# A change to a kernel

A Trainium2 kernel in raw Bass. Each change is traced through the code before it is run; then its result is given, and at the end why.

## The inputs

From the reference program:

~~~python
D_MODEL = 1024
BATCH = 1
SEQ = 256
DEPTH = 2
RET_HEADS = 4
RET_DK = 256
RET_DV = 512
RET_CHUNK = 128
MLA_HEADS = 8
MLA_NOPE = 128
MLA_ROPE = 64
MLA_V = 128
MLA_Q_RANK = 256
MLA_KV_RANK = 256
ATTN_Q_BLOCK = 128
MOBA_HEADS = 16
MOBA_DH = D_MODEL // MOBA_HEADS
MOBA_BLOCK = 256
MOBA_TOPK = 3
MOBA_Q_CHUNK = 32
ROPE_THETA = 10000.0
LN_EPS = 1e-5
RMS_EPS = 1e-6
NEG = -1e30
DN_ALPHA = (2.0 * DEPTH) ** 0.25
DN_BETA = (8.0 * DEPTH) ** -0.25
N_EVEN = (DEPTH + 1) // 2
N_ODD = DEPTH // 2
RET_W = RET_HEADS * RET_DV
MLA_W = MLA_HEADS * MLA_V
MOBA_W = MOBA_HEADS * MOBA_DH
EVEN_SPLITS = (RET_HEADS * RET_DK, RET_HEADS * RET_DK, RET_W, RET_W,
               MLA_Q_RANK, MLA_KV_RANK, MLA_ROPE, MLA_W)
EVEN_IN = sum(EVEN_SPLITS)
ODD_SPLITS = (MOBA_W, MOBA_W, MOBA_W, MOBA_W)
ODD_IN = sum(ODD_SPLITS)
DEPTH_2 = 1
CHUNK = 64
ATT_HEADS = 8
ATT_HEAD_DIM = 64
ATT_WIDTH = ATT_HEADS * ATT_HEAD_DIM
N_PREV_CHUNKS = 8
BAND_CHUNKS = N_PREV_CHUNKS + 1
SSD_CONV = 4
def setup_inputs(seed=0):
    out = dict(first_inputs(seed))
    for name, value in second_inputs(seed + 1).items():
        if name != "x":
            out[name + "_2"] = value
    return out
def setup_inputs(seed=0):
    import zlib
    import numpy as np
    out = dict(_drawn_inputs(seed))
    spreads = {}
    factors = {'q_norm_even': 8.0, 'kv_norm_even': 8.0, 'rel_bias_2': 8.0, 'conv_b_2': 6.454}
    for name, (base, spread) in spreads.items():
        noise = np.random.default_rng([zlib.crc32(name.encode()), seed]).standard_normal(out[name].shape)
        drawn = base * np.exp(spread * noise) if base else spread * noise
        out[name] = __import__('jax').numpy.asarray(drawn.astype(out[name].dtype))
    for name, factor in factors.items():
        out[name] = (out[name] * factor).astype(out[name].dtype)
    return out
~~~

## The kernel

This version passes the check below. Parts that the changes do not touch are left out, as marked.

~~~python
from contextlib import ExitStack
import numpy as np
import concourse.bass as bass
from concourse import mybir
F32 = mybir.dt.float32
F32R = mybir.dt.float32r
I32 = mybir.dt.int32
ALU = mybir.AluOpType
ACT = mybir.ActivationFunctionType
AX = mybir.AxisListType.X
P = 128
S = 256
# ... lines 13 to 22 left out
MOBA_HEADS, DH = 16, 64
BAND_HEADS = 8
SSD_HEADS, SSD_P, SSD_N, SSD_G = 16, 64, 128, 2
CONV_DIM = 1536
CONV_TILES = CONV_DIM // P
TAPS = 4
REL_CLIP = 256
# ... lines 30 to 33 left out
C_ID, C_TRI, C_ONES, C_MASK = 0, 128, 256, 384
# ... lines 35 to 43 left out
HALF = 1024
# ... lines 45 to 90 left out
class Piece:
    def __init__(self, chunk, src, nk, k0, cols, order=None, rows=0):
        self.chunk, self.src, self.nk, self.k0, self.cols = chunk, src, nk, k0, cols
# ... lines 94 to 112 left out
def plan(w):
# ... lines 114 to 120 left out
    def load(c, ap, k0, nk, c0, cols=NCOL, order=None, acts_k0=None, src=None, width=None):
        p = Piece(c, src if src is not None else rows(ap, k0, nk, c0, cols), nk,
# ... lines 123 to 130 left out
    def step(*s):
        steps.append(s)
# ... lines 133 to 142 left out
    for n in range(4):
        c = chunk("tok", "x", NCOL, "copy_tok", dst=("R1", 2048, n * NCOL))
# ... lines 145 to 169 left out
    for n in range(2):
        c = chunk("feat", "x", NCOL, "silu_feat", dst=("R1", n * 1024))
# ... lines 172 to 180 left out
    load(c_pe, None, 0, 2, 0, src=[uq[:, k, :, NOPE:NOPE + ROPE] for k in range(2)], acts_k0=0)
    step("epi", c_pe)
    for n in range(2):
        c = chunk("feat", "ranks", NCOL, "copy_feat", dst=("R3", n * 1024))
        load(c, None, 0, 2, 0, src=[uq[:, k, 4 * n:4 * n + 4, 0:NOPE] for k in range(2)], acts_k0=0)
# ... lines 186 to 189 left out
        load(c, None, 0, 2, 0, src=[ukv[:, k, 4 * n:4 * n + 4, 0:NOPE] for k in range(2)], acts_k0=2)
        step("epi", c)
    def mla_values(n):
        c = chunk("tok", "ranks", NCOL, "copy_tok", dst=("R1", 1024, 2048 + n * NCOL))
        load(c, None, 0, 2, 0, src=[ukv[:, k, 4 * n:4 * n + 4, NOPE:] for k in range(2)], acts_k0=2)
# ... lines 195 to 208 left out
    def pipeline(first, count, per_unit, between):
        assert max(between) <= count + LAG + 1
        def values_at(m):
            return m + LAG + 2 if per_unit == 2 and m + LAG + 2 < count else m + LAG + 1
        after = []
        for n in range(count + LAG + 2):
# ... lines 215 to 238 left out
            for f in between.get(n, ()):
# ... lines 240 to 246 left out
    between = {0: [lambda: mla_values(1)]}
    between.update({n: [out_piece[n - 1]] for n in range(1, 9)})
    for n, f in enumerate(by_halves(out_piece[8]) + by_halves(out_piece[9]), 9):
        between[n] = [f]
    pipeline(0, MLA_HEADS, 1, between)
# ... lines 252 to 264 left out
    def moba_part(part, n):
# ... lines 266 to 269 left out
        if part == 2:
            return halves_of(lambda: chunk("tok", "x", NCOL, "copy_tok", dst=("R1", 1024, n * NCOL)), w["w_in_odd"], c0)
        return halves_of(lambda: chunk("feat", "x", NCOL, "silu_feat", dst=("R1", 2048 + n * 1024)), w["w_in_odd"], c0)
# ... lines 273 to 279 left out
    first.home, second.home = "R3", "R1"
# ... lines 281 to 331 left out
    between = {n: [f] for n, f in enumerate(whole_ones + half_ones)}
    between[3].insert(0, lambda: rope_of(0, 1))
    between[6].insert(0, lambda: rope_of(1, 1))
    for n, m in ((13, 0), (15, 1)):
        for i, f in enumerate(by_halves(lambda m=m: moba_out(0, m, 4))):
            between[n + i] = [f]
    between[16] += [last_pieces, lambda: step("wide_first", rows_pieces["v"])]
    between[17] = [lambda: first_of_last("sides", 2)]
    between[18] = [lambda: step("wide_hi", rows_pieces["v"])]
    between[19] = [lambda: first_of_last("out", 1)]
    pipeline(8, MOBA_HEADS, 2, between)
# ... lines 343 to 351 left out
    step("rows_of", (rows_pieces["v"], 0, 0, 8))
    step("mix_turn", 1)
    step("rows_of", (rows_pieces["v"], 1, 0, 8))
    step("epi", rows_pieces["v"].chunk)
    step("rows_of", (rows_pieces["dt"], 1, 0, 8))
    step("mix_end", rows_pieces["dt"].n + 2)
    c_dt = rows_pieces["dt"].chunk
    step("dt_copy", c_dt)
    for n in range(3):
        c = chunk("feat", "x", NCOL, "conv_in", dst=4 * n)
# ... lines 362 to 367 stand in the diff
            step("epi", c_dt)
            step("softplus", 0)
        load(c, w["w_in_2"], 4, 4, SX + n * NCOL)
        step("epi", c)
        if n:
# ... lines 373 to 378 stand in the diff
    parts = []
    for n in range(2):
        parts += halves_of(lambda n=n: chunk("tok", "x", NCOL, "silu_tok", dst=("zb", 1024, n * NCOL)), w["w_in_2"], SZ + n * NCOL)
    for n in range(2):
        parts += halves_of(lambda n=n: chunk("feat", "x", NCOL, "copy_feat", dst=("R3", n * 1024)), w["w_in_2"], SQ + n * NCOL)
    def second_v():
        c = chunk("tok", "x", NCOL // 2, "copy_tok", dst=("R3", NCOL, 2048 + NCOL // 2))
        load(c, w["w_in_2"], 0, 8, SV + NCOL // 2, NCOL // 2)
        c.pieces[0].full = True
        step("epi", c)
# ... lines 389 to 400 stand in the diff
        for st in sts:
            step(*st)
        two()
        if ("ssd_gate", 0) in sts:
            step("ssd_scale", 0)
    ys3 = []
    def second_out(k0, n, nk=4):
        if len(ys3) <= n:
            ys3.append(chunk("tok", "cat2", NCOL, "add", n=n))
        load(ys3[n], w["w_out_2"], k0, nk, n * NCOL)
    between = {}
    for n, k0, m in ((0, 4, 0), (2, 4, 1), (4, 8, 0), (6, 8, 1)):
        for i, f in enumerate(by_halves(lambda k0=k0, m=m: second_out(k0, m))):
            between[n + i] = [f]
    for n, m in ((8, 0), (9, 1)):
        between[n] = [lambda m=m: second_out(0, m, 2)]
    between[11] = [lambda: second_out(2, 0, 1)]
    pipeline(24, BAND_HEADS, 2, between)
# ... lines 419 to 447 left out
def build(nc, w, out):
# ... lines 449 to 476 left out
    with ExitStack() as ctx:
        def sb(name, shape, dt=F32):
            return ctx.enter_context(nc.sbuf_tensor(name, shape, dt))
        def sem(name):
            return ctx.enter_context(nc.semaphore(name))
# ... lines 482 to 489 left out
        with nc.sbuf_tensor("b_hi", [P, 2 * HALF], F32R) as b_hi, nc.sbuf_tensor("b_lo", [P, 2 * HALF], F32R) as b_lo:
            pass
        R1 = sb("R1", [P, 4096])
        R2 = sb("R2", [P, 4096])
        with nc.sbuf_tensor("v_hi", [P, 2 * HALF], F32R) as v_hi, nc.sbuf_tensor("v_lo", [P, 2 * HALF], F32R) as v_lo:
# ... lines 495 to 499 left out
        turned = sb("turned", [P, TURNED, 3 * P])
        gated = sb("gated", [P, 2, S])
        half_neg_t = sb("half_neg", [P, 1])
        ssd_c = sb("ssd_c", [P, 10, 2 * SSD_HEADS])
        dt_sel = sb("dt_sel", [P, SSD_HEADS])
        conv_c = cst[:, C_CONV:C_CONV + 60].rearrange("p (a k) -> p a k", a=5)
        stats = sb("stats", [P, 64])
        r_row = sb("r_row", [P, S])[:, :]
        soft = sb("soft", [P, PROBS, 2, 2])
# ... lines 509 to 514 stand in the diff
        acc = ctx.enter_context(nc.psum_tensor("acc", [P, 4, 2, 512], F32))
        aux = acc[:, 2:4].rearrange("p a b n -> p (a b) n")
        ident = cst[:, C_ID:C_ID + P]
        tri = cst[:, C_TRI:C_TRI + P]
        ones = cst[:, C_ONES:C_ONES + P]
        causal = cst[:, C_MASK:C_MASK + 3 * P]
        decay = tmp[:, 0:RET_HEADS * 3 * P].rearrange("p (h n) -> p h n", h=RET_HEADS)
        region = {"R1": R1, "R2": R2, "R3": R3, "zb": zb}
        ln_g_col, ln_b_col = cst[:, C_LNG:C_LNG + 16], cst[:, C_LNB:C_LNB + 16]
        mix_col, mlp_col = cst[:, C_MIX:C_MIX + 8], cst[:, C_MLP:C_MLP + 8]
# ... lines 525 to 528 left out
        x_T = R1[:, 2048:4096].rearrange("p (k s) -> p k s", k=KD)
        early = probs.rearrange("p a n -> p (a n)")[:, 2 * 3 * P:]
        acts = {"x": (x_hi, x_lo), "ranks": (cat_hi[:, 20:24], cat_lo[:, 20:24]), "cat": (cat_hi, cat_lo),
                "cat2": (cat2_hi, cat2_lo), "ff": (cat2_hi, cat2_lo)}
        q_pe = R2[:, 0:1024].rearrange("p (g s) -> p g s", g=4)
        k_pe = R2[:, 1024:1280].rearrange("p (g s) -> p g s", g=1)
        bias = zb[:, 2048:4096].rearrange("p (h n) -> p h n", h=BAND_HEADS)
        conv_in = R2[:, 0:CONV_TILES * (S + 3)].rearrange("p (c s) -> p c s", c=CONV_TILES)
        conv_out = R1[:, 0:CONV_TILES * S].rearrange("p (c s) -> p c s", c=CONV_TILES)
        conv_acc = [aux[:, 2 * (n % 2):2 * (n % 2) + 2, :].rearrange("p b (f s) -> p (b f) s", f=2) for n in range(3)]
        b_T, c_T = conv_out[:, 8:10], conv_out[:, 10:12]
        x_dt = R2[:, 0:2048].rearrange("p (b h n) -> p b h n", b=2, h=SSD_HEADS)
        y_ssd = R2[:, 2048:4096].rearrange("p (b h n) -> p b h n", b=2, h=SSD_HEADS)
# ... lines 542 to 551 stand in the diff
                 "out_landed", "hi_half", "hi_ready", "lo_ready", "lo_ready_pool", "lo_first", "piece_half", "piece_used", "acc_read_act",
                 "acc_read_dve", "angles_ready", "trig_ready", "x_hi_ready", "x_lo_ready", "x_lo_odd", "rope_cos", "rope_sin", "rope_ready",
                 "rot_ready", "tanh_ready", "ret_scored", "ret_decayed", "ret_summed", "ret_centred", "ret_var",
                 "ret_rstd", "ret_scaled", "ret_turned", "ret_hi", "ret_lo", "squares_ready", "squares_summed",
                 "mean_square", "rank_rstd", "diag_ready", "ranks_spread", "ranks_scaled", "ranks_hi", "ranks_lo", "scores_ready",
                 "negmax_ready", "exp_ready", "probs_ready", "probs_turned", "turned_copied", "values_ready",
                 "out_read", "cat_hi_ready", "cat_lo_ready", "var_ready", "rstd_ready", "normed_turned",
                 "rows_var", "rows_rstd", "rows_half", "rows_done", "rows_turned", "rows_hi", "rows_lo", "normed_hi", "normed_lo", "pool_own", "dve_own", "act_own", "pe_own",
                 "conv_first", "conv_read", "conv_tanh", "dt_copied", "dt_summed", "dt_exp_in", "dt_exp", "dt_ln_in", "dt_ln", "a_ready", "cum_turned", "cum_stored", "cums_ready",
                 "seg_rows", "seg_exp", "m_ready", "silu_ready", "far_ready", "far_read", "cb_ready", "cb_read", "xs_turned", "xs_read", "y_near",
                 "y_far_ready", "y_read", "edge_ready", "edge_exp", "y_gated", "y_sq", "y_rstd", "relu_ready", "ff_hi", "ff_lo",
                 "tokens_used", "tokens_summed", "last_squared", "gain_ready", "first_scaled", "half_ready", "cols_set", "pad_ready", "final_ready",
                 "wide_first", "mix_used", "mix_var", "mix_rstd", "mix_row", "mix_squared", "mix_mean", "mix_r", "mix_diag", "mix_spread", "mix_half", "row_scale", "mix_turned", "mix_hi", "mix_lo")
        sems = {n: sem(n) for n in names}
        def due(name, value):
            return sems[name], value
        block = ctx.enter_context(nc.Block())
# ... lines 569 to 576 left out
            def wait(self):
                self.eng.wait_ge(sems[self.last[0]], self.last[1])
# ... lines 579 to 585 left out
        def room_of(p):
            if p.home == "R3":
                return v_hi[:, :], v_lo[:, :]
            if p.home == "R1":
# ... lines 590 to 645 left out
        n_spread = [p.n for p in pieces if p.order == "spread"]
# ... lines 647 to 693 left out
        for at, p in enumerate(loading):
            p.slot = at % RAW_SLOTS
            p.slot_before = loading[at - RAW_SLOTS] if at >= RAW_SLOTS else None
            srcs = p.src if isinstance(p.src, list) else [p.src]
            if p.n < 2:
                srcs = [p.src[:, 0:2], p.src[:, 2:4]]
# ... lines 700 to 712 left out
        waiting = {at for at, (s0, s1) in enumerate(zip(steps, steps[1:])) if s0[0] in ("piece", "rest") and s1[0] in ("scores", "ssd_cb", "ssd_last", "ssd_turn")}
        scale_at = [s[0] for s in steps].index("ssd_scale")
        waiting.add(max(at for at in range(scale_at) if steps[at][0] == "rest"))
# ... lines 716 to 746 left out
        def epi_dst(c):
            i = c.info["dst"]
            if c.layout == "tok":
                r, width, c0 = i
                if r == "R1" and width == 2048:
                    return R1[:, :].rearrange("p (t n) -> p t n", t=T)[:, :, c0:c0 + NCOL]
# ... lines 753 to 760 left out
        def _(sp):
# ... lines 762 to 770 left out
            for p in loading:
# ... lines 772 to 792 left out
                for i, src in enumerate(p.srcs):
                    dst = raw[:, p.slot, i * per:(i + 1) * per]
                    if len(src.shape) == 3:
                        dst = dst.rearrange("p (a b) -> p a b", a=src.shape[1])
                    if n < 2 and i:
                        if n == 0:
                            load_x_T(1)
                        sp.dma_start(dst, src).then_inc(sems[f"raw_rest{n}"], 16)
                        continue
                    sp.dma_start(dst, src).then_inc(raw_landed[p.slot], 16)
# ... lines 803 to 811 left out
        def _(pe):
# ... lines 813 to 844 left out
            def keep_busy(bank, count):
                for _ in range(count):
                    ins = pe.matmul(bank[:, 0:S], ident, cst[:, 0:S], start=True, stop=True)
# ... lines 848 to 1023 left out
            def mix_turn(t):
                if t:
                    keep_busy(acc[:, v_piece.chunk.pair, 1, :], BUSY_MIX)
                for h in range(2):
                    pe.wait_ge(*due("mix_row", 2 * t + h + 1))
                    for k in range(4 * h, 4 * h + 4):
                        ins = pe.transpose(aux[:, 2 * t + h, (k % 4) * P:(k % 4 + 1) * P], res[:, t, k * P:(k + 1) * P], ident)
# ... lines 1031 to 1042 left out
            def turn_rows(t, h):
                pe.wait_ge(*due("rows_done" if h else "rows_half", t + 1))
                for k in range(4 * h, 4 * h + 4):
                    ins = pe.transpose(aux[:, 2 * t + h, (k % 4) * P:(k % 4 + 1) * P], res[:, t, k * P:(k + 1) * P], ident)
# ... lines 1047 to 1057 left out
                state["x"] += 1
            def turn_tokens(src, per_bank_signal, tiles=range(KD)):
                for f in tiles:
                    for t in range(T):
                        ins = pe.transpose(aux[:, f // 2, (f % 2) * S + t * P:(f % 2) * S + (t + 1) * P],
                                           src[:, t, f * P:(f + 1) * P], ident)
                    if f % 2:
                        ins.then_inc(sems[per_bank_signal], 1)
            def near(i):
                b, g = i // 2, i % 2
# ... lines 1068 to 1077 stand in the diff
            norms = [0]
            pe.wait_ge(*due("warm_ready", 1))
            for _ in range(WARM):
                ins = pe.matmul(acc[:, 3, 1, 0:S], gated[:, 0, 0:P], gated[:, 0, :], start=True, stop=True)
            own(ins)
            for s in steps:
                kind, i = s
                if kind == "piece":
                    product(i, 0 if i.split else None)
                elif kind == "rest":
# ... lines 1088 to 1130 left out
                elif kind == "ret_turn":
# ... lines 1132 to 1136 left out
                    for half in range(2):
# ... lines 1138 to 1142 left out
                        for f in range(2):
                            for t in range(T):
                                c0 = h * RET_DV + (2 * half + f) * P
                                ins = pe.transpose(aux[:, 1 - half, f * S + t * P:f * S + (t + 1) * P], gate[:, t, c0:c0 + P], ident)
# ... lines 1147 to 1191 left out
                elif kind == "turn":
# ... lines 1193 to 1197 left out
                    for o0, c0 in ((0, 0), (P, P), (2 * P, 2 * P)):
                        ins = pe.transpose(aux[:, 1, o0:o0 + P], pr[:, c0:c0 + P], ident)
                    own(ins, "probs_turned")
                elif kind == "values" and i < 8:
# ... lines 1202 to 1208 left out
                    v, vs = R1[:, 2048:4096].rearrange("p (t n) -> p t n", t=T), slice(a * P, (a + 1) * P)
# ... lines 1210 to 1213 left out
                elif kind == "values" and i % 2:
# ... lines 1215 to 1220 left out
                    if a < 24:
                        v, h0 = R1[:, 0:2048].rearrange("p (t n) -> p t n", t=T), a - 8
# ... lines 1223 to 1238 left out
                                ins = pe.matmul(aux[:, 2, 2 * r + t:2 * r + t + 1], sq[:, 2 * r + k, t * P:(t + 1) * P],
                                                ones[:, 0:1], start=(k == 0), stop=(k == 1))
                    own(ins, "squares_summed")
                elif kind == "rank_spread":
                    pe.wait_ge(*due("diag_ready", 1))
                    own(pe.matmul(aux[:, 3, :], ones, R3[:, 1024:1536], start=True, stop=True), "ranks_spread")
                elif kind == "dt_sum":
                    pe.wait_ge(*due("dt_copied", 1))
                    for t in range(T):
                        ins = pe.matmul(acc[:, i.pair, 1, t * SSD_HEADS:(t + 1) * SSD_HEADS], gated[:, 0, t * P:(t + 1) * P], dt_sel[:, :], start=True, stop=True)
# ... lines 1249 to 1263 stand in the diff
                            ins = pe.matmul(aux[:, 2 + n // 4, (n % 4) * P:(n % 4 + 1) * P], b_T[:, g, s0:s0 + P],
# ... lines 1265 to 1283 stand in the diff
                    for h in range(2):
                        pe.wait_ge(*due("y_gated", h + 1))
                        turn_tokens(R2[:, 2048:4096].rearrange("p (t n) -> p t n", t=T), "normed_turned", range(4 * h, 4 * h + 4))
                elif kind == "final":
                    pass
        @block.scalar
        def _(act):
            own = Own(act, "act_own")
            def turned_hi(t0, gain, hi, signal):
                for b in range(4):
                    act.wait_ge(*due("normed_turned", t0 + b + 1))
                    for f in range(2):
                        k = 2 * b + f
                        ins = act.activation(hi[:, k, :], aux[:, b, f * S:(f + 1) * S], ACT.Copy, scale=gain[:, k:k + 1])
                    own(ins, signal)
            scratch = probs.rearrange("p a n -> p (a n)")[:, 0:D]
            def row_squares(t, h):
# ... lines 1301 to 1304 left out
                own(act.activation(scratch[:, hs], res[:, t, hs], ACT.Square, scale=D ** -0.5, accum_out=stats[:, 38 + 2 * t + h:39 + 2 * t + h]),
                    "mix_squared")
            def last_squares(t, c0, c1, at):
                own(act.activation(scratch[:, 0:c1 - c0], res[:, t, c0:c1], ACT.Square, scale=D ** -0.5, accum_out=stats[:, at:at + 1]), "last_squared")
                own.wait()
            def row_hi(t):
                for b in range(4):
                    act.wait_ge(*due("mix_turned", 2 * t + b // 2 + 1))
                    for k in range(2 * b, 2 * b + 2):
                        ins = act.activation(x_hi[:, k, t * P:(t + 1) * P], aux[:, 2 * t + k // 4, (k % 4) * P:(k % 4 + 1) * P], ACT.Copy, scale=mix_col[:, k:k + 1])
                    own(ins, "mix_hi")
            for at, s in enumerate(steps):
                kind, i = s
                if kind == "piece":
                    if at in waiting and steps[at + 1][0] == "ssd_turn":
# ... lines 1320 to 1360 left out
                elif kind == "mix_spread":
                    act.wait_ge(*due("mix_spread", 1))
                    own(act.activation(r_row, aux[:, 3, 0:S], ACT.Copy), "row_scale")
                elif kind == "mix_end":
                    hi_rest(act, own, i)
                elif kind == "mlp_split":
                    for b in range(2 * i, 2 * i + 2):
                        act.wait_ge(*due("normed_turned", TURNS["mlp"] + b + 1))
                        for f in range(2):
                            k = 2 * b + f
                            ins = act.activation(x_hi[:, k, :], aux[:, b, f * S:(f + 1) * S], ACT.Copy, scale=mlp_col[:, k:k + 1])
# ... lines 1372 to 1387 left out
                elif kind == "epi":
                    c = i
                    a2 = acc[:, c.pair, :, 0:c.width] if c.layout == "tok" else acc[:, c.pair, :, :]
                    if c.scaled and c.epilogue == "copy_tok":
                        act.wait_ge(*due("piece_used", c.pieces[-1].n + 1))
                        act.wait_ge(*due("mix_r", T))
                        for t in range(T):
                            ins = act.activation(epi_dst(c)[:, t], a2[:, t], ACT.Copy, scale=mix_r[:, t:t + 1])
                        own(ins, "acc_read_act")
                    elif c.scaled and c.epilogue == "silu_tok":
                        act.wait_ge(*due("piece_used", c.pieces[-1].n + 1))
                        act.wait_ge(*due("mix_half", 1))
                        for t in range(T):
                            ins = act.activation(epi_dst(c)[:, t], a2[:, t], ACT.Tanh, scale=half_r[:, t:t + 1])
# ... lines 1402 to 1405 left out
                    elif c.epilogue.startswith("silu"):
                        act.wait_ge(*due("piece_used", c.pieces[-1].n + 1))
                        own(act.activation(epi_dst(c), a2, ACT.Tanh, scale=0.5), "tanh_ready")
# ... lines 1409 to 1418 left out
                        a4 = a2.rearrange("p b (f s) -> p (b f) s", s=S)
                        own(act.activation(rot_products(n)[:, 0, 0:m, :], a4[:, 0:m, :], ACT.Copy), "acc_read_act")
                    elif c.epilogue == "keep_ranks":
                        act.wait_ge(*due("piece_used", c.pieces[-1].n + 1))
                        own(act.activation(R3[:, 0:1024].rearrange("p (b n) -> p b n", b=2), a2, ACT.Square), "squares_ready")
                        own(act.activation(R3[:, 2048:3072].rearrange("p (b n) -> p b n", b=2), a2, ACT.Copy), "acc_read_act")
                    elif c.epilogue == "conv_in":
                        act.wait_ge(*due("pad_ready", 1))
                        act.wait_ge(*due("acc_read_dve", c.read_count))
# ... lines 1428 to 1433 stand in the diff
                            f = 4 * m + j
                            ins = act.activation(conv_acc[m][:, j, :], conv_in[:, f, 0:S], ACT.Identity, scale=conv_c[:, 0, f:f + 1], bias=conv_c[:, 4, f:f + 1])
                            if j % 2:
                                own(ins, "conv_first")
                    elif c.epilogue == "relu2":
                        n = c.info["dst"]
                        act.wait_ge(*due("piece_used", c.pieces[-1].n + 1))
                        if n:
                            act.wait_ge(*due("acc_read_dve", c.read_count - 1))
                        own(act.activation(tmp[:, 0:1024].rearrange("p (b n) -> p b n", b=2), a2, ACT.Relu), "relu_ready")
# ... lines 1444 to 1451 left out
                elif kind == "ret_values":
# ... lines 1453 to 1456 left out
                    for t in range(T):
                        v = gate[:, t, h * RET_DV:(h + 1) * RET_DV]
                        ins = act.activation(v, v, ACT.Copy, scale=stats[:, 40 + 2 * (h % 2) + t:41 + 2 * (h % 2) + t])
# ... lines 1460 to 1466 left out
                elif kind == "scores":
# ... lines 1468 to 1471 left out
                    act.activation(pr[:, 0:P], pr[:, 0:P], ACT.Exp, scale=-1.0, bias=nm[:, 0:1], accum_out=sm[:, 0:1])
                    own(act.activation(pr[:, P:], pr[:, P:], ACT.Exp, scale=-1.0, bias=nm[:, 1:2], accum_out=sm[:, 1:2]), "exp_ready")
# ... lines 1474 to 1488 left out
                elif kind == "final":
# ... lines 1490 to 1498 left out
                    for v in (tmp[:, 0:NCOL], tmp[:, NCOL:D]):
                        own(act.activation(v, v, ACT.Copy, scale=stats[:, 44:45]), "first_scaled")
                    act.wait_ge(*due("gain_ready", 4))
                    act.wait_ge(*due("rstd_ready", 2))
                    for c0 in (0, NCOL):
                        v = tmp[:, D + c0:D + c0 + S]
                        own(act.activation(v, v, ACT.Copy, scale=stats[:, 45:46]), "first_scaled")
# ... lines 1506 to 1508 left out
                    own(act.activation(conv_in[:, 4 * n:4 * n + 4, 0:S], conv_acc[n], ACT.Tanh), "conv_tanh")
                elif kind == "softplus":
                    act.wait_ge(*due("dt_exp_in", 1))
                    act.activation(ssd_c[:, 3, :], ssd_c[:, 3, :], ACT.Exp)
                    act.wait_ge(*due("tables_landed", 16))
                    own(act.activation(ssd_c[:, 5, 0:16], cst[:, C_A:C_A + 16], ACT.Exp), "dt_exp")
                    act.wait_ge(*due("dt_ln_in", 1))
                    own(act.activation(ssd_c[:, 6, :], ssd_c[:, 4, :], ACT.Ln), "dt_ln")
                elif kind == "ssd_cums":
# ... lines 1518 to 1534 stand in the diff
        @block.vector
        def _(dve):
            own = Own(dve, "dve_own")
            rot = [0]
            def low_first(n):
                p = pieces[n]
                if p.full and pool_share(p) in (0, 1, REST):
                    lo_prep(dve, own, n, 0, p.nk // 2 - (pool_share(p) == 1), "lo_first")
            def low_rest(n):
# ... lines 1544 to 1588 left out
            def row_stats(src, count, at, slot):
                st = stats[:, at:at + 6 * count]
                for m in range(count):
                    own(dve.bn_stats(st[:, 6 * m:6 * m + 6], src[:, m * 512:(m + 1) * 512]))
# ... lines 1593 to 1660 left out
                        k = 2 * b + f
                        ins = dve.scalar_tensor_tensor(lo[:, k, :], aux[:, b, f * S:(f + 1) * S], gain[:, k:k + 1],
                                                       hi[:, k, :].bitcast(F32), ALU.mult, ALU.subtract)
                    own(ins, signal)
            def last_add(t, c0, c1, bank, signal=None):
                v = res[:, t, c0:c1]
                own(dve.scalar_tensor_tensor(v, bank, mlp_scale[:, t:t + 1], v, ALU.mult, ALU.add), signal)
            def rows_scale(n):
                return r_row.rearrange("p (a s) -> p a s", a=1).to_broadcast([P, n, S])
            def masked(i):
# ... lines 1671 to 1677 stand in the diff
                y = y_ssd[:, b, 8 * g:8 * g + 8, :].rearrange("p h n -> p (h n)")
                own(dve.tensor_tensor(y, y, aux[:, 2 + g, :], ALU.add), "y_read")
                own.wait()
                own(dve.scalar_tensor_tensor(y, y, mix_r[:, b:b + 1], zb[:, i * 512:(i + 1) * 512], ALU.mult, ALU.mult))
                own.wait()
                own(dve.bn_stats(stats[:, 8 + 6 * i:14 + 6 * i], y))
            own(dve.memset(gated[:, :, :], 0.0), "warm_ready")
            held_low = None
            for at, s in enumerate(steps):
                kind, i = s
# ... lines 1688 to 1710 left out
                elif kind == "epi":
                    c = i
                    a2 = acc[:, c.pair, :, :]
                    if c.epilogue == "rotate":
                        n = rot_n[c.n]
                        if n < 4:
# ... lines 1717 to 1721 left out
                            sin = trig[:, 0, 0:1, :].to_broadcast([P, 2, S])
                            cos = trig[:, 0, 1:2, :].to_broadcast([P, 2, S])
# ... lines 1724 to 1754 left out
                    elif c.epilogue == "conv_in":
                        dve.wait_ge(*due("piece_used", c.pieces[-1].n + 1))
                        dve.wait_ge(*due("row_scale", 1))
# ... lines 1758 to 1763 left out
                    elif c.scaled and c.epilogue == "copy_feat":
                        dve.wait_ge(*due("piece_used", c.pieces[-1].n + 1))
                        scale = DH ** -0.5 if c.info["dst"] == ("R3", 0) else 1.0
                        dst = R3[:, c.info["dst"][1]:c.info["dst"][1] + 1024]
                        own(dve.scalar_tensor_tensor(dst.rearrange("p (f s) -> p f s", f=4), a2.rearrange("p b (f s) -> p (b f) s", f=2), scale, rows_scale(4),
# ... lines 1769 to 1777 left out
                    elif c.epilogue == "copy_dt":
                        dve.wait_ge(*due("dt_summed", 1))
                        for t in range(T):
                            hs = slice(t * SSD_HEADS, (t + 1) * SSD_HEADS)
                            ins = dve.scalar_tensor_tensor(ssd_c[:, 0, hs], a2[:, 1, hs], mix_r[:, t:t + 1], cst[:, C_DT:C_DT + 16], ALU.mult, ALU.add)
# ... lines 1783 to 1786 left out
                        own(dve.scalar_tensor_tensor(ssd_c[:, 3, :], ssd_c[:, 0, :], -1.0, ssd_c[:, 0, :], ALU.mult, ALU.min), "dt_exp_in")
# ... lines 1788 to 1800 left out
                elif kind == "rope":
# ... lines 1802 to 1807 left out
                    own(dve.tensor_tensor(sw, sw, trig[:, 1, 0:1, :].to_broadcast([P, m, S]), ALU.mult), "rope_sin")
# ... lines 1809 to 1811 left out
                elif kind == "rank_sums":
# ... lines 1813 to 1815 left out
                    own(dve.tensor_tensor(R3[:, 1024:1536].rearrange("p (n l) -> p n l", n=4),
                                          ident.rearrange("p (a l) -> p a l", a=1).to_broadcast([P, 4, P]),
                                          stats[:, 50:54].rearrange("p (n l) -> p n l", l=1).to_broadcast([P, 4, P]), ALU.mult), "diag_ready")
# ... lines 1819 to 1886 left out
                elif kind == "gate":
# ... lines 1888 to 1893 left out
                    if u < 16:
                        g = R1[:, u * S:(u + 1) * S] if u < 8 else R1[:, 2048 + (u - 8) * S:2048 + (u - 7) * S]
# ... lines 1896 to 1945 left out
                elif kind == "mix_rows":
# ... lines 1947 to 1973 left out
                    for t in range(T):
                        ins = dve.tensor_scalar(gated[:, 1, t * P:(t + 1) * P], ident, mix_r[:, t:t + 1], None, ALU.mult)
# ... lines 1976 to 1978 left out
                    own(dve.tensor_reduce(dt_sel[:, :], ident.rearrange("p (g h) -> p h g", h=SSD_HEADS), AX, ALU.add))
                    own(dve.tensor_scalar(conv_c[:, :, :], conv_c[:, :, :], 0.5, None, ALU.mult), "pad_ready")
                    dve.wait_ge(*due("bias_landed", 16 * BAND_HEADS))
                    own(dve.memset(bias[0:64, :, 0:64], NEG), "half_ready")
# ... lines 1983 to 2019 left out
                elif kind == "conv_end":
                    n = i
                    dve.wait_ge(*due("conv_tanh", n + 1))
                    own(dve.scalar_tensor_tensor(conv_out[:, 4 * n:4 * n + 4, :], conv_in[:, 4 * n:4 * n + 4, 0:S], 1.0, conv_acc[n],
                                                 ALU.add, ALU.mult), "silu_ready")
# ... lines 2025 to 2027 left out
                elif kind == "softplus":
                    e, u, t, z = ssd_c[:, 3, :], ssd_c[:, 4, :], ssd_c[:, 1, :], ssd_c[:, 7, :]
# ... lines 2030 to 2044 left out
                    own(dve.tensor_tensor(t, t, ssd_c[:, 6, :], ALU.mult))
# ... lines 2046 to 2048 left out
                    own(dve.scalar_tensor_tensor(t, ssd_c[:, 0, :], 0.0, t, ALU.max, ALU.add))
                    own.wait()
                    a_row = ssd_c[:, 5, 0:16].rearrange("p (a n) -> p a n", a=1).to_broadcast([P, T, 16])
                    own(dve.scalar_tensor_tensor(ssd_c[:, 2, :].rearrange("p (t n) -> p t n", t=T), t.rearrange("p (t n) -> p t n", t=T),
                                             -1.0, a_row, ALU.mult, ALU.mult), "a_ready")
                elif kind == "ssd_cums":
                    cum, edge, far = ssd_c[:, 6, :], ssd_c[:, 7, :], ssd_c[:, 8, :]
                    dve.wait_ge(*due("cums_ready", 1))
                    own.wait()
                    own(dve.tensor_copy(cum, aux[:, 3, 0:32]))
                    own(dve.tensor_copy(edge, aux[:, 3, 0:32]))
                    own(dve.tensor_copy(cum_T[0:2 * SSD_HEADS, :], aux[0:2 * SSD_HEADS, 3, P:2 * P]), "cum_turned")
                    own.wait()
                    own(dve.tensor_tensor(far, aux[:, 3, 32:64], cum, ALU.subtract), "edge_ready")
                elif kind == "ssd_cb":
                    dve.wait_ge(*due("cb_ready", 1))
                    own(dve.tensor_tensor(R1[:, 3072:3584].rearrange("p (n l) -> p n l", n=4), aux[:, 2, :].rearrange("p (n l) -> p n l", n=4),
                                          tri.rearrange("p (a l) -> p a l", a=1).to_broadcast([P, 4, P]), ALU.mult))
                    own(dve.tensor_copy(R1[:, 3584:3840], aux[:, 3, 0:256]), "cb_read")
                    low_of(*held_low)
                    held_low = None
# ... lines 2070 to 2081 stand in the diff
                                          ALU.mult), "far_ready")
# ... lines 2083 to 2096 stand in the diff
                    own.wait()
                    ag = ssd_c[:, 3, 0:8].rearrange("p (n v) -> p n v", v=2)
                    for n in range(4):
                        own(dve.bn_aggr(ag[:, n, :], stats[:, 8 + 6 * n:14 + 6 * n]))
                    own.wait()
                    ms = ssd_c[:, 3, 8:12]
                    own(dve.tensor_tensor(ms, ag[:, :, 0], ag[:, :, 0], ALU.mult))
                    own.wait()
                    own(dve.scalar_tensor_tensor(ms, ms, 4.0 * LN_EPS, ag[:, :, 1], ALU.add, ALU.add), "y_sq")
                    low_of(*held_low)
                    held_low = None
                elif kind == "ssd_scale":
                    y2 = R2[:, 2048:4096]
                    dve.wait_ge(*due("y_rstd", 1))
                    for n in (0, 2, 1, 3):
                        v = y2[:, n * 512:(n + 1) * 512]
                        own(dve.tensor_scalar(v, v, ssd_c[:, 3, 12 + n:13 + n], None, ALU.mult), "y_gated" if n > 1 else None)
                    low_of(*held_low)
                    held_low = None
                elif kind == "ssd_turn":
# ... lines 2117 to 2126 left out
        def _(pool):
# ... lines 2128 to 2138 left out
            def inverse_root(o, i, signal):
                n = i.shape[1]
                own(pool.tensor_tensor(o, i, half_neg.to_broadcast([P, n]), ALU.pow), signal)
            own(pool.memset(half_neg, -0.5))
            own.wait()
            low_prep(0)
            pool.wait_ge(*due("x_hi_ready", 4))
            pool.wait_ge(x_T_landed[3], 16)
            own(pool.tensor_tensor(x_lo[:, 6:8, :], x_T[:, 6:8, :], x_hi[:, 6:8, :].bitcast(F32), ALU.subtract), "x_lo_last")
            low_prep(1)
            pool.dma_start(tmp[:, 0:RET_HEADS * 3 * P], w["decay"]).then_inc(sems["decay_landed"], 16)
            def gains(l):
                pool.dma_start(R2[:, 0:1024], w["ln_g"][l:l + 1].to_broadcast([P, D])).then_inc(sems["gb_landed"], 16)
# ... lines 2152 to 2158 stand in the diff
                    if i.split:
                        low_first(i.n + 2)
                    elif i.n + 2 < len(pieces):
                        low_prep(i.n + 2)
                elif kind == "rest":
                    low_rest(i.n + 2)
                elif kind == "epi" and i.epilogue == "rotate":
                    c = i
                    n = rot_n[c.n]
                    pr, o = rot_products(n), rot_dst(c, n)
# ... lines 2169 to 2179 left out
                    own(pool.tensor_tensor(o, pr[:, 0, 0:m, :], trig[:, 1, 1:2, :].to_broadcast([P, m, S]), ALU.mult), "rope_cos")
# ... lines 2181 to 2209 left out
                elif kind == "mlp_split":
                    if i:
                        pool.wait_ge(*due("normed_turned", 8))
                        pool.dma_start(R2[:, 0:1024], w["norm_final_w_2"].to_broadcast([P, D])).then_inc(sems["gb_landed"], 16)
                elif kind == "low" and i == MLA_HEADS - 1:
                    pool.wait_ge(*due("scores_ready", MLA_HEADS))
                    gains(0)
                elif kind == "gate" and i == 10:
                    pool.wait_ge(*due("rope_ready", 6))
                    gains(1)
                elif kind == "low" and i == 8:
                    pool.wait_ge(*due("acc_read_dve", Y_READS[0]))
                    table = w["rel_bias_2"]
                    for h in range(BAND_HEADS):
                        src = bass.AP(table.tensor, h * (2 * REL_CLIP + 1) + REL_CLIP + 1 - P, [[1, P], [1, S]])
                        pool.dma_start(bias[:, h, :], src).then_inc(sems["bias_landed"], 16)
# ... lines 2226 to 2239 stand in the diff
                elif kind == "final":
                    pool.wait_ge(*due("gb_landed", 80))
                    pool.wait_ge(*due("ff_lo", FF_CHUNKS))
                    pool.wait_ge(*due("ff_hi", FF_CHUNKS))
                    pool.wait_ge(*due("acc_read_dve", FINAL_READS))
                    own(pool.tensor_tensor(tmp[:, 0:NCOL], res[:, 0, 0:NCOL], R2[:, 0:NCOL], ALU.mult), "gain_ready")
                    own(pool.tensor_tensor(tmp[:, D:D + S], res[:, 1, 0:S], R2[:, 0:S], ALU.mult), "gain_ready")
                    pool.wait_ge(*due("tokens_summed", 1))
                    own(pool.tensor_tensor(tmp[:, NCOL:D], res[:, 0, NCOL:D], R2[:, NCOL:D], ALU.mult), "gain_ready")
                    pool.wait_ge(*due("var_ready", 1))
# ... lines 2250 to 2282 left out
~~~

## The check

Each version is built for the chip and then run in the instruction-level simulator with its race detector on. The run must end, and the outputs must be finite and agree with the reference within bounds. A version can fail by a data race, a semaphore race, a deadlock, NaN or inf, wrong values, a read of memory that it has not written, or a refusal by the build. The simulator fills memory that was never written with NaN and refuses most reads of bytes that still belong to an earlier tile.

## Change 1, to the kernel above

~~~diff
--- before.py
+++ after.py
@@ -362,6 +362,8 @@
         load(c, w["w_in_2"], 0, 4, SX + n * NCOL)
         if n:
             step("conv", 2 * (n - 1))
+            if n == 1:
+                step("ssd_cums", 0)
         else:
             step("mix_spread", 0)
             step("dt_sum", c_dt)
@@ -373,6 +375,7 @@
             step("conv", 2 * (n - 1) + 1)
         if n == 1:
             step("conv_end", 0)
+            step("ssd_spread", 0)
         if n == 2:
             step("conv", 4)
             step("conv_end", 1)
@@ -389,12 +392,14 @@
     parts[0]()
     step("conv", 5)
     step("conv_end", 2)
+    step("ssd_seg", 0)
     parts[1]()
     z_end = steps.pop()
-    step("ssd_cums", 0)
+    step("ssd_xs", 0)
+    step("ssd_seg", 1)
     steps.append(z_end)
-    between = [[("ssd_cb", 0), ("ssd_xs", 0), ("ssd_far", 0), ("ssd_xs", 1)], [("ssd_rows", 0)], [("ssd_rows", 1)], [("ssd_rows", 2)], [("ssd_rows", 3)],
-               [("ssd_last", 0), ("ssd_gate", 0)], [("ssd_turn", 0)]]
+    between = [[("ssd_cb", 0), ("ssd_rows", 0), ("ssd_xs", 1), ("ssd_far", 0)], [("ssd_rows", 1), ("ssd_seg", 2), ("ssd_far", 1)],
+               [("ssd_rows", 2), ("ssd_seg", 3)], [("ssd_rows", 3)], [("ssd_last", 0), ("ssd_gate", 0)], [("ssd_turn", 0)], []]
     for f, sts in zip(parts[2:] + [second_v], between):
         one, two = by_halves(f)
         one()
@@ -509,6 +514,11 @@
         sb("cat_gap", [P, 208])
         with nc.sbuf_tensor("cat_hi", [P, 24, S], F32R) as cat_hi, nc.sbuf_tensor("cat_lo", [P, 24, S], F32R) as cat_lo:
             pass
+        with ExitStack() as over_cat2:
+            seg = [None] * 4
+            for i in (2, 0, 3, 1):
+                over_cat2.enter_context(nc.sbuf_tensor(f"seg_gap{i}", [P, 8, P], F32))
+                seg[i] = over_cat2.enter_context(nc.sbuf_tensor(f"seg{i}", [P, 8, P], F32))
         cat2_hi = sb("cat2_hi", [P, 16, S], F32R)
         cat2_lo = sb("cat2_lo", [P, 16, S], F32R)
         zb = sb("zb", [P, 4096])
@@ -542,10 +552,9 @@
         x_far = R3[:, 3072:4096].rearrange("p (h n) -> p h n", h=SSD_HEADS)
         y_far = tmp[:, 1024:2048].rearrange("p (h n) -> p h n", h=SSD_HEADS)
         cb = R1[:, 3072:3840].rearrange("p (b g n) -> p b g n", b=3, g=2)
-        seg = R1[:, 0:2048].rearrange("p (i h n) -> p i h n", i=2, h=8)
         cum_T = tmp[:, 0:P]
         raw_landed = [sem(f"raw_landed{i}") for i in range(RAW_SLOTS)]
-        cum_spread = [sem(f"cum_spread{i}") for i in range(2)]
+        cum_spread = [sem(f"cum_spread{i}") for i in range(4)]
         rot_swapped = [sem(f"rot_swapped{i}") for i in range(2)]
         x_T_landed = [sem(f"x_T_landed{i}") for i in range(4)]
         names = ("tables_landed", "decay_landed", "x_landed", "early_landed", "raw_rest0", "raw_rest1", "warm_ready", "x_lo_last", "gb_landed", "bias_landed",
@@ -1068,10 +1077,8 @@
                 pe.wait_ge(*due("m_ready", i + 1))
                 if i >= 2:
                     pe.wait_ge(*due("y_read", i - 1))
-                if i == 0:
-                    pe.wait_ge(*due("far_read", 1))
                 for h in range(8):
-                    ins = pe.matmul(aux[:, 2 + g, h * SSD_P:(h + 1) * SSD_P], seg[:, i % 2, h, :],
+                    ins = pe.matmul(aux[:, 2 + g, h * SSD_P:(h + 1) * SSD_P], seg[i][:, h, :],
                                     x_dt[:, b, 8 * g + h, :], start=True, stop=True)
                 own(ins, "y_near")
             v_ret = R1[:, :].rearrange("p (t n) -> p t n", t=T)
@@ -1249,15 +1256,14 @@
                     own(ins, "dt_summed")
                 elif kind == "ssd_cums":
                     pe.wait_ge(*due("a_ready", 1))
-                    pe.wait_ge(*due("silu_ready", 2))
+                    pe.wait_ge(*due("row_scale", 1))
                     a = ssd_c[:, 2, :]
                     pe.matmul(aux[0:32, 3, P:2 * P], a, tri, start=True, stop=True)
                     pe.matmul(aux[:, 3, 0:32], tri, a, start=True, stop=True)
                     own(pe.matmul(aux[:, 3, 32:64], ones, a, start=True, stop=True), "cums_ready")
                 elif kind == "ssd_cb":
                     pe.wait_ge(*due("silu_ready", 3))
-                    pe.wait_ge(*due("cum_turned", 1))
-                    pe.wait_ge(*due("edge_ready", 1))
+                    pe.wait_ge(*due("xs_read", 1))
                     for b, (s0, l0) in enumerate(((0, 0), (P, P), (0, P))):
                         for g in range(2):
                             n = 2 * b + g
@@ -1265,19 +1271,20 @@
                                             c_T[:, g, l0:l0 + P], start=True, stop=True)
                     own(ins, "cb_ready")
                 elif kind == "ssd_xs":
-                    pe.wait_ge(*due("edge_ready", 1) if i == 0 else due("cb_read", 1))
+                    if i == 0:
+                        pe.wait_ge(*due("silu_ready", 2))
                     for f in range(8):
-                        ins = pe.transpose(aux[:, 2 * i + f // 4, (f % 4) * P:(f % 4 + 1) * P], conv_out[:, f, i * P:(i + 1) * P], ident)
+                        ins = pe.transpose(aux[:, 2 - 2 * i + f // 4, (f % 4) * P:(f % 4 + 1) * P], conv_out[:, f, i * P:(i + 1) * P], ident)
                     own(ins, "xs_turned")
                 elif kind == "ssd_rows":
                     if i:
                         near(i - 1)
-                    if i == 0:
-                        pe.wait_ge(*due("far_ready", 1))
-                        for g in range(2):
-                            ins = pe.matmul(aux[:, g, :], cb[:, 2, g, :],
-                                            x_far[:, 8 * g:8 * g + 8, :].rearrange("p h n -> p (h n)"), start=True, stop=True)
-                        own(ins, "y_far_ready")
+                elif kind == "ssd_far" and i:
+                    pe.wait_ge(*due("far_ready", 1))
+                    for g in range(2):
+                        ins = pe.matmul(aux[:, g, :], cb[:, 2, g, :],
+                                        x_far[:, 8 * g:8 * g + 8, :].rearrange("p h n -> p (h n)"), start=True, stop=True)
+                    own(ins, "y_far_ready")
                 elif kind == "ssd_last":
                     near(3)
                 elif kind == "ssd_turn":
@@ -1428,6 +1435,8 @@
                         m = c.info["dst"] // 4
                         if m < 2:
                             act.wait_ge(*due("mix_lo", 8))
+                        if m == 1:
+                            act.wait_ge(*due("edge_ready", 1))
                         if m == 2:
                             act.wait_ge(*due("silu_ready", 1))
                         for j in range(4):
@@ -1518,17 +1527,15 @@
                     act.wait_ge(*due("edge_ready", 1))
                     act.activation(ssd_c[:, 7, :], ssd_c[:, 7, :], ACT.Exp)
                     own(act.activation(ssd_c[:, 8, :], ssd_c[:, 8, :], ACT.Exp), "edge_exp")
-                elif kind == "ssd_rows":
+                elif kind == "ssd_seg":
                     b, g = i // 2, i % 2
                     cum = ssd_c[:, 6, 16 * b + 8 * g:16 * b + 8 * g + 8]
-                    if i >= 2:
-                        act.wait_ge(*due("y_near", i - 1))
-                    act.wait_ge(cum_spread[i % 2], 16 * (i // 2 + 1))
+                    act.wait_ge(cum_spread[i], 16)
                     for h in range(8):
-                        ins = act.activation(seg[:, i % 2, h, :], seg[:, i % 2, h, :], ACT.Relu, scale=-1.0, bias=cum[:, h:h + 1])
+                        ins = act.activation(seg[i][:, h, :], seg[i][:, h, :], ACT.Relu, scale=-1.0, bias=cum[:, h:h + 1])
                     own(ins, "seg_rows")
                     own.wait()
-                    own(act.activation(seg[:, i % 2], seg[:, i % 2], ACT.Exp, scale=-1.0), "seg_exp")
+                    own(act.activation(seg[i][:, :, :], seg[i][:, :, :], ACT.Exp, scale=-1.0), "seg_exp")
                 elif kind == "ssd_turn":
                     turned_hi(TURNS["ssd", 0], ssdn_col, cat2_hi[:, 4:12, :], "normed_hi")
                     hi_first(act, own, held_hi)
@@ -1671,7 +1678,7 @@
                 b, g = i // 2, i % 2
                 dve.wait_ge(*due("seg_exp", i + 1))
                 dve.wait_ge(*due("cb_read", 1))
-                own(dve.tensor_tensor(seg[:, i % 2], seg[:, i % 2], cb[:, b, g:g + 1, :].to_broadcast([P, 8, P]), ALU.mult), "m_ready")
+                own(dve.tensor_tensor(seg[i][:, :, :], seg[i][:, :, :], cb[:, b, g:g + 1, :].to_broadcast([P, 8, P]), ALU.mult), "m_ready")
             def finish(i):
                 b, g = i // 2, i % 2
                 dve.wait_ge(*due("y_near", i + 1))
@@ -2070,12 +2077,14 @@
                 elif kind == "ssd_xs":
                     b = i
                     dve.wait_ge(*due("xs_turned", b + 1))
-                    xs = aux[:, 2 * b:2 * b + 2, :].rearrange("p c (h n) -> p (c h) n", n=SSD_P)
+                    xs = aux[:, 2 - 2 * b:4 - 2 * b, :].rearrange("p c (h n) -> p (c h) n", n=SSD_P)
                     dt = ssd_c[:, 1, 16 * b:16 * b + 16].rearrange("p (h n) -> p h n", n=1).to_broadcast([P, 16, SSD_P])
                     skip = cst[:, C_SKIP:C_SKIP + 16].rearrange("p (h n) -> p h n", n=1).to_broadcast([P, 16, SSD_P])
                     own(dve.tensor_tensor(x_dt[:, b], xs, dt, ALU.mult))
+                    if b == 0:
+                        dve.wait_ge(*due("silu_ready", 3))
                     own(dve.tensor_tensor(y_ssd[:, b], xs, skip, ALU.mult), "xs_read")
-                elif kind == "ssd_far":
+                elif kind == "ssd_far" and i == 0:
                     dve.wait_ge(*due("edge_exp", 1))
                     own.wait()
                     own(dve.tensor_tensor(x_far, x_dt[:, 0], ssd_c[:, 8, 0:16].rearrange("p (h n) -> p h n", n=1).to_broadcast([P, 16, SSD_P]),
@@ -2083,14 +2092,14 @@
                 elif kind == "ssd_rows":
                     if i:
                         finish(i - 1)
-                    else:
-                        dve.wait_ge(*due("y_far_ready", 1))
-                        own(dve.tensor_tensor(y_far, aux[:, 0:2, :].rearrange("p c (h n) -> p (c h) n", n=SSD_P),
-                                              ssd_c[:, 7, 16:32].rearrange("p (h n) -> p h n", n=1).to_broadcast([P, 16, SSD_P]), ALU.mult),
-                            "far_read")
-                        own.wait()
-                        own(dve.tensor_tensor(y_ssd[:, 1], y_ssd[:, 1], y_far, ALU.add))
                     masked(i)
+                elif kind == "ssd_far":
+                    dve.wait_ge(*due("y_far_ready", 1))
+                    own(dve.tensor_tensor(y_far, aux[:, 0:2, :].rearrange("p c (h n) -> p (c h) n", n=SSD_P),
+                                          ssd_c[:, 7, 16:32].rearrange("p (h n) -> p h n", n=1).to_broadcast([P, 16, SSD_P]), ALU.mult),
+                        "far_read")
+                    own.wait()
+                    own(dve.tensor_tensor(y_ssd[:, 1], y_ssd[:, 1], y_far, ALU.add))
                 elif kind == "ssd_last":
                     finish(3)
                 elif kind == "ssd_gate":
@@ -2152,7 +2161,7 @@
                 pool.dma_start(R2[:, 1024:2048], w["ln_b"][l:l + 1].to_broadcast([P, D])).then_inc(sems["gb_landed"], 16)
             def spread(i):
                 src = bass.AP(w["cums"].tensor, 8 * i * P, [[0, P], [1, 8 * P]])
-                pool.dma_start(seg[:, i % 2].rearrange("p h n -> p (h n)"), src).then_inc(cum_spread[i % 2], 16)
+                pool.dma_start(seg[i][:, :, :].rearrange("p h n -> p (h n)"), src).then_inc(cum_spread[i], 16)
             for s in steps:
                 kind, i = s
                 if kind == "piece":
@@ -2226,14 +2235,10 @@
                 elif kind == "ssd_cums":
                     pool.wait_ge(*due("cum_turned", 1))
                     pool.dma_start(w["cums"], cum_T[0:2 * SSD_HEADS, :]).then_inc(sems["cum_stored"], 16)
-                elif kind == "ssd_xs" and i == 1:
+                elif kind == "ssd_spread":
                     pool.wait_ge(*due("cum_stored", 16))
-                    pool.wait_ge(*due("xs_turned", 2))
-                    spread(0)
-                    spread(1)
-                elif kind == "ssd_rows" and 0 < i < 3:
-                    pool.wait_ge(*due("y_near", i))
-                    spread(i + 1)
+                    for n in range(4):
+                        spread(n)
                 elif kind == "ssd_gate":
                     pool.wait_ge(*due("y_sq", 1))
                     inverse_root(ssd_c[:, 3, 12:16], ssd_c[:, 3, 8:12], "y_rstd")
~~~

### Trace

1. The hunks in order.
 - Plan: `ssd_cums` moves to after `conv` 0. New steps are `ssd_spread` after `conv_end` 0, `ssd_seg` 0..3, and `ssd_far` 1. `ssd_xs` 0 moves ahead of the popped `z_end`. `between` keeps 7 entries, the last empty.
 - Buffers: four `seg` tensors and four gaps lie over the bytes of `cat2_hi`/`cat2_lo`. The R1 `seg` goes, and `cum_spread` has 4 semaphores.
 - PE: `near` reads `seg[i]` and loses its `far_read` wait. `ssd_cums` waits `row_scale`, `ssd_cb` waits `xs_read` 1, `ssd_xs` uses banks `2 - 2*i`, and the far product moves to `ssd_far` 1.
 - ACT: `conv_in` with m=1 waits `edge_ready`, and `ssd_seg` replaces `ssd_rows`.
 - DVE: `masked` uses `seg[i]`, xs uses the swapped banks and a `silu_ready` 3 wait, and `y_far` moves to `ssd_far` 1.
 - Pool: `ssd_spread` issues all four broadcasts.

2. Layout. Each gap and seg is 8*128*4 = 4096 bytes per partition, and the eight total 32 KiB. `cat2_hi` plus `cat2_lo` is 2*16*256*4 = 32 KiB, so the footprint does not grow. In order: seg2 sits at 4-8 KiB (cat2_hi k 4..7), seg0 at 12-16 (hi k 12..15), seg3 at 20-24 (lo k 4..7), seg1 at 28-32 (lo k 12..15). `zb` starts after this and is untouched. The earlier `cat_hi`/`cat_lo` pair shares the same base and covers 48 KiB.

3. Can the spreads overwrite `cat` bytes still being read? `ssd_spread` waits `cum_stored` 16, which follows `cum_turned`, which follows PE's `cums_ready`. That PE instruction lies behind the earlier layer's output products and waits `a_ready`, computed from the second block's input. Producers of `cat` precede its products. Closed.

4. Can `cat2` be written while seg is live? The printed early writer is `turned_hi(..., cat2_hi[:, 4:12, :])` at `ssd_turn`, over seg2; its low counterpart covers seg3. It waits `normed_turned`, which PE raises after `y_gated`; DVE raises that in `ssd_scale`, after `finish(3)` waits `y_near` 4. All near products have read seg by then. Closed.

5. PSUM for the cumulants: aux bank 3, columns 0:64 and 128:256. The preceding occupant is `mix_spread`, read by ACT into `r_row` with signal `row_scale`; PE now waits for that. Mix-turn reads by DVE precede `a_ready` on DVE. The next occupant is `conv_acc[1]` (banks 2,3), written by ACT at m=1 after `act.wait_ge(*due("edge_ready", 1))`. `edge_ready` is the last DVE read of bank 3, and `own.wait()` stands between it and the three copies. `conv_acc[0]` is in banks 0,1, so work on m=0 does not collide. Closed.

6. Does the early cumulant step deadlock? PE needs `a_ready`, from `softplus` at n=0, and `row_scale`, from `mix_spread` at n=0. Both precede. DVE reaches `ssd_cums` after `conv` 0, fed by ACT's epi for n=0. ACT's m=1 wait on `edge_ready` is in the epi of n=1, after the step everywhere. Pool stalls on `cum_turned`, while its `piece` steps prepare two pieces ahead, so PE already has what it needs up to that step. No cycle.

7. `ssd_xs` 0: `2 - 2*0 + f//4` gives banks 2 and 3. PE waits `silu_ready` 2, so `conv_end` 1 has read `conv_acc[1]`; conv_out f 0..7 is exactly chunks 0 and 1. DVE writes `x_dt[:, 0]`, R2[0:1024], inside conv_in rows 0..3 (4*259 = 1036), finished with `conv_end` 0. `y_ssd[:, 0]` is R2[2048:3072], rows 7..11 of conv_in. Could chunk 2 still be read? The new wait on `silu_ready` 3 precedes that write. Closed.

8. `ssd_cb` writes banks 2 (n=0..3) and 3 (n=4,5) after `xs_read` 1, whose increment is on the second of two in-order DVE reads. `ssd_xs` 1 uses banks 0 and 1. Its wait was dropped, but PE passed `silu_ready` 3 in `ssd_cb`, so `conv_acc[2]` (banks 0,1) has been read. It no longer touches cb's banks. Closed.

9. Far path: DVE's `ssd_far` 0 has `own.wait()` after the xs 1 writes, then raises `far_ready`. PE's `ssd_far` 1 waits it and overwrites banks 0,1, whose xs readers are done. `cb_read` precedes on DVE, so cb block 2 is present. DVE then reads into `y_far` with `ssd_c[:, 7, 16:32]`; `edge_exp` was already awaited. The next printed use of banks 0,1 is `turn_tokens` after `y_gated`, so dropping the `far_read` wait from near(0) leaves no conflict: near uses banks 2,3.

10. Near loop by hand. i=0: `m_ready` 1 follows `cb_read` on DVE, so bank 2 is free; x_dt block 0 is covered by `xs_read` 1. i=2: `y_read` 1 frees bank 2, and x_dt block 1 precedes `far_ready`, already awaited. i=3: `y_read` 2 frees bank 3. Is the `y_ssd[:, 1]` sum complete before `finish(2)`? The add in `ssd_far` 1 is followed by `finish(1)`, whose `own.wait()` covers it. The Trainium skill (VectorE page) warns that DRAIN does not protect a same-engine read-after-write; this wait does.

11. `ssd_seg`: each `cum_spread[i]` rises once to 16, from one DMA, and one semaphore per buffer avoids the shared-count hazard. Order: ACT seg 0,1 before rows 0,1; seg 2 after rows 1 and before rows 2; seg 3 before rows 3. So `seg_exp` 1..4 meets masked(0..3) in order. The bias `cum` was written before `edge_ready`, which ACT awaited. Relu to Exp has `own.wait()`. No stall cycle.

12. `cum_T` is tmp[0:128], now live during the conv steps until `cum_stored`. The DVE conv lines are left out; the printed conv operands use `conv_acc` and `conv_in`, not tmp.

13. Held preparation: `waiting` looks for pieces before `ssd_cb`, `ssd_last` and `ssd_turn`. Entries 0, 4 and 5 begin with those steps right after `one()`, and `ssd_scale` still follows `two()` of entry 4. zip pairs seven callables with seven lists, so `second_v` still runs. The bodies of `low_of` and `by_halves` are partly unseen, but their step pattern is kept.

14. Weighing: no fault found. The riskiest new access is the spread DMA into old `cat` bytes, closed by `pool.wait_ge(*due("cum_stored", 16))` and the chain behind it. Remaining doubt lies in unprinted users of tmp and of piece homes. The forecast is a pass.

Verdict before the run: it passes the check (chance of passing: 77 in 100).

### Result

The version passed the check. It also gave the right result on a Trainium2 chip.

## Why change 1 passed

A near version failed with a data race:

~~~text
RaceCondition: Single-core race (core 0)
WRITE(R2) without proper synchronization with prior op READ(R2) which is DVE instruction #583, but this WRITE is only synchronized with DVE instructions through #582.
Prior Instruction I-8944 : DVE TensorScalarPtr wait:S[conv_tanh]>=3 out=[dt.float32@R1_set+2048:[[4096, 128], [1, 1024]]] in=[dt.float32@R2_set+2072:[[4096, 128], [259, 4], [1, 256]], 1, dt.float32@acc_set+2048:[[4096, 128], [1, 1024]]] op0=AluOpType.add reverse0=False op1=AluOpType.mult reverse1=False apply_transpose=False is_tensor_scalar_addr=False is_scalar_tensor_tensor=True is_tensor_tensor_scan=False negate_second_output=False  update:S[silu_ready]++1
[cut]
~~~

From that version to this one:

~~~diff
--- before.py
+++ after.py
@@ -2082,4 +2082,6 @@
                     skip = cst[:, C_SKIP:C_SKIP + 16].rearrange("p (h n) -> p h n", n=1).to_broadcast([P, 16, SSD_P])
                     own(dve.tensor_tensor(x_dt[:, b], xs, dt, ALU.mult))
+                    if b == 0:
+                        dve.wait_ge(*due("silu_ready", 3))
                     own(dve.tensor_tensor(y_ssd[:, b], xs, skip, ALU.mult), "xs_read")
                 elif kind == "ssd_far" and i == 0:
~~~

The riskiest place is the early `ssd_xs` 0. Its `y_ssd[:, 0]` product writes R2[2048:3072]; `conv_end` 2 reads `conv_in` rows 8 to 11 as four 256-element runs from 2072, the last ending at 3105.

Before the change, PE waited `silu_ready` 3 in `ssd_cb` ahead of the `ssd_xs` 0 transposes, so `xs_turned` 1 already implied that `conv_end` 2 had finished. The change moves `ssd_xs` 0 ahead and lets PE wait only `silu_ready` 2. DVE's `if b == 0: dve.wait_ge(*due("silu_ready", 3))` restores the order.

The near version differs only by that wait. Its message names the prior read, DVE #583: `in=R2_set+2072`, `[259, 4]`, with `update:S[silu_ready]++1` and `conv_tanh` >= 3, which is `conv_end` 2. The R2 write was ordered only through #582. The message is cut before it names the writer. The added wait stands directly before the `y_ssd[:, 0]` product, also on DVE, whose range overlaps that read; `x_dt[:, 0]` does not overlap it, and the `ssd_xs` 1 writes already follow PE's `silu_ready` 3 wait in `ssd_cb`. So that product is the writer.

The deciding rule follows from the message and the repair: for the race detector, DVE program order alone does not order a write after an earlier DVE read. The Trainium skill's VectorE page warns about same-engine read-after-write.

The `x_dt[:, 0]` write, R2[0:1024], needs less: it lies in rows 0 to 3, which `conv_end` 0 finished reading.

The trace in hindsight. The forecast was right. Step 7 decided it: it gave the R2[2048:3072] range, the overlap with rows 7 to 11, and the wait on `silu_ready` 3. The near version's race confirms it. Step 14 named the spread DMA as riskiest; that is a ranking which no run shows to be wrong, though the near version broke at the step 7 place. Steps 6 (Pool preparing "two pieces ahead"), 12 (DVE conv lines left out, users of `tmp`) and 13 (`low_of`, `by_halves`) rested partly on unprinted lines; the pass settles these doubts for the simulator, and the chip gave the right result too.

To carry over. When a step is moved ahead of another whose semaphore wait it used to inherit, check each buffer the moved step writes, row by row, against reads that the old wait covered, including reads by the same engine.
